# A change to a kernel

A Trainium2 kernel in Tile. Each change is traced through the code before it is run; then its result is given, and at the end why.

## The inputs

From the reference program:

~~~python
D_MODEL = 1024
BATCH = 1
SEQ = 1024
DEPTH = 2
HEAD_DIM = 64
A_HEADS = 4
A_WIDTH = A_HEADS * HEAD_DIM
DILATED_PATTERNS = ((128, 1), (512, 4), (2048, 16))
ALIBI_MAX_EXP = 8.0
B_HEADS = 6
B_Q_RANK = 256
B_KV_RANK = 128
B_NOPE = 64
B_ROPE = 32
B_V = 64
B_QK = B_NOPE + B_ROPE
B_WIDTH = B_HEADS * B_V
C_HEADS = 6
C_KV_HEADS = 2
C_WIDTH = C_HEADS * HEAD_DIM
C_KV_WIDTH = C_KV_HEADS * HEAD_DIM
MIX_WIDTH = A_WIDTH + B_WIDTH + C_WIDTH
GRID_W = 64
ROPE_THETA = 10000.0
Q_BLOCK = 128
NORM_EPS = 1e-6
MASK_VALUE = -1e30
IN_SPLITS = (A_WIDTH, A_WIDTH, A_WIDTH, A_WIDTH,
             B_Q_RANK, B_KV_RANK, B_ROPE, B_WIDTH,
             C_WIDTH, C_KV_WIDTH, C_KV_WIDTH, C_WIDTH)
IN_COLS = sum(IN_SPLITS)
kernel_name = 'hybrid_dilated_mla_axial_gqa_encoder'
_drawn_inputs = setup_inputs
def setup_inputs(seed: int = 0) -> dict:
    key = jax.random.key(seed)
    ks = jax.random.split(key, 16)
    def nrm(k, shape, scale):
        return jax.random.normal(k, shape, jnp.float32) * scale
    def gain(k, shape):
        return 1.0 + 0.02 * jax.random.normal(k, shape, jnp.float32)
    return {
        'x': jax.random.normal(ks[0], (BATCH, SEQ, D_MODEL), jnp.float32),
        'norm_g': gain(ks[1], (DEPTH, D_MODEL)),
        'w_in': nrm(ks[2], (DEPTH, D_MODEL, IN_COLS), D_MODEL ** -0.5),
        'a_q_norm_g': gain(ks[3], (DEPTH, HEAD_DIM)),
        'a_k_norm_g': gain(ks[4], (DEPTH, HEAD_DIM)),
        'b_q_lat_norm_g': gain(ks[5], (DEPTH, B_Q_RANK)),
        'b_kv_lat_norm_g': gain(ks[6], (DEPTH, B_KV_RANK)),
        'w_b_q_up': nrm(ks[7], (DEPTH, B_Q_RANK, B_HEADS * B_QK), B_Q_RANK ** -0.5),
        'w_b_kv_up': nrm(ks[8], (DEPTH, B_KV_RANK, B_HEADS * (B_NOPE + B_V)), B_KV_RANK ** -0.5),
        'b_q_norm_g': gain(ks[9], (DEPTH, B_QK)),
        'b_k_norm_g': gain(ks[10], (DEPTH, B_QK)),
        'c_q_norm_g': gain(ks[11], (DEPTH, HEAD_DIM)),
        'c_k_norm_g': gain(ks[12], (DEPTH, HEAD_DIM)),
        'w_out': nrm(ks[13], (DEPTH, MIX_WIDTH, D_MODEL), MIX_WIDTH ** -0.5),
    }
def setup_inputs(seed=0):
    import zlib
    import numpy as np
    out = dict(_drawn_inputs(seed))
    spreads = {}
    factors = {'norm_g': 8.0,
     'a_q_norm_g': 8.0,
     'a_k_norm_g': 8.0,
     'b_q_lat_norm_g': 8.0,
     'b_kv_lat_norm_g': 8.0,
     'b_q_norm_g': 8.0,
     'b_k_norm_g': 8.0,
     'c_q_norm_g': 8.0,
     'c_k_norm_g': 8.0}
    for name, (base, spread) in spreads.items():
        noise = np.random.default_rng([zlib.crc32(name.encode()), seed]).standard_normal(out[name].shape)
        drawn = base * np.exp(spread * noise) if base else spread * noise
        out[name] = jnp.asarray(drawn.astype(out[name].dtype))
    for name, factor in factors.items():
        out[name] = (out[name] * factor).astype(out[name].dtype)
    return out
~~~

## The kernel

This version passes the check below. Parts that the changes do not touch are left out, as marked.

~~~python
import math
from contextlib import ExitStack
import concourse.bass as bass
import concourse.tile as tile
from concourse import mybir
from concourse._compat import with_exitstack
F32 = mybir.dt.float32
F32R = mybir.dt.float32r
I32 = mybir.dt.int32
AF = mybir.ActivationFunctionType
ALU = mybir.AluOpType
AX = mybir.AxisListType
P = 128
SEQ = 1024
NCH = SEQ // P
DEPTH = 2
EPS = 1e-6
RSQRT_SEED = 0x5F3759DF
LAT = 416
BQK = 96
AH, BH, CH = 4, 6, 6
N_U = 29
@with_exitstack
def hybrid_encoder(
    ctx: ExitStack,
    tc: tile.TileContext,
    x_t, norm_g, w_lat, w_v, w_a, w_c, w_g, w_q_up, w_kv_up, w_out,
    a_g, lat_g, b_g, c_g,
    ident_in, cosc_in, sinc_in, cosb_in, sinb_in, bias_in,
    out_t,
):
    nc = tc.nc
    V, G, A, T = nc.vector, nc.gpsimd, nc.scalar, nc.tensor
    cp = ctx.enter_context(tc.tile_pool(name="consts", bufs=1))
    sp = ctx.enter_context(tc.tile_pool(name="work", bufs=1))
    pp = ctx.enter_context(tc.tile_pool(name="psum", bufs=2, space=bass.MemoryType.PSUM))
    dp = ctx.enter_context(tc.tile_pool(name="scratch", bufs=1, space=bass.MemoryType.DRAM))
    ctx.enter_context(tc.manual_schedule())
    uid = [0]
    def nm(s):
        uid[0] += 1
        return f"{s}_{uid[0]}"
    def U(dt=F32, shape=(P, SEQ)):
        return sp.tile(list(shape), dt, tag="U", name=nm("u"), bufs=N_U)
    def QB(dt=F32, shape=(P, 1152)):
        return sp.tile(list(shape), dt, tag="QB", name=nm("qb"), bufs=8)
    def H(dt=F32, shape=(P, 512)):
        return sp.tile(list(shape), dt, tag="H", name=nm("h"), bufs=6)
    def WR(dt=F32, shape=(P, 512)):
        return sp.tile(list(shape), dt, tag="Wr", name=nm("wr"), bufs=3)
    def WH(shape=(P, 512)):
        return sp.tile(list(shape), F32R, tag="Wh", name=nm("wh"), bufs=4)
    def WL(shape=(P, 512)):
        return sp.tile(list(shape), F32R, tag="Wl", name=nm("wl"), bufs=4)
    def SM(n, tag="sm", bufs=1, dt=F32):
        return sp.tile([P, n], dt, tag=tag, name=nm(tag), bufs=bufs)
    def PS():
        return pp.tile([P, 1024], F32, tag="S", name=nm("S"), bufs=2)
    def PT():
        return pp.tile([P, 512], F32, tag="T", name=nm("T"), bufs=4)
    def PA():
        return pp.tile([P, 512], F32, tag="T", name=nm("acc"), bufs=4)
    def f32(ap):
        return ap.bitcast(F32)
    ident = cp.tile([P, P], F32, name="ident")
    nc.sync.dma_start(ident, ident_in)
    ones = cp.tile([P, P], F32, name="ones")
    V.memset(ones, 1.0)
    cosc = cp.tile([P, NCH, 64], F32, name="cosc")
    sinc = cp.tile([P, NCH, 64], F32, name="sinc")
    cosb = cp.tile([P, NCH, 32], F32, name="cosb")
    sinb = cp.tile([P, NCH, 32], F32, name="sinb")
    def load_tables():
        nc.sync.dma_start(cosb, cosb_in)
        nc.sync.dma_start(sinb, sinb_in)
        nc.sync.dma_start(cosc, cosc_in)
        nc.sync.dma_start(sinc, sinc_in)
    def rsqrt(x, n, tag):
        y = SM(n, tag + "y", 2)
        a = SM(n, tag + "a", 1)
        yi, xi = y.bitcast(I32), x.bitcast(I32)
        V.tensor_scalar(yi, xi, 1, None, ALU.logical_shift_right)
        V.tensor_scalar(yi, yi, -1, RSQRT_SEED, ALU.mult, ALU.add)
        for _ in range(3):
            V.tensor_tensor(a, y, y, ALU.mult)
            V.scalar_tensor_tensor(a, a, -0.5, x, ALU.mult, ALU.mult)
            V.scalar_tensor_tensor(y, a, 1.5, y, ALU.add, ALU.mult)
        return y
    def head_factors(ss, reps, n, r, r2, tag):
        m = NCH * reps
        t = SM(m, tag + "t", 1)
        if r is None:
            V.tensor_scalar(t, ss, 1.0 / n, EPS, ALU.mult, ALU.add)
            return rsqrt(t, m, tag)
        tv = t.rearrange("p (c h) -> p c h", h=reps)
        V.tensor_tensor(tv, ss.rearrange("p (c h) -> p c h", h=reps),
                        r2.unsqueeze(2).to_broadcast([P, NCH, reps]), ALU.mult)
        V.tensor_scalar(t, t, 1.0 / n, EPS, ALU.mult, ALU.add)
        y = rsqrt(t, m, tag)
        yv = y.rearrange("p (c h) -> p c h", h=reps)
        V.tensor_tensor(yv, yv, r.unsqueeze(2).to_broadcast([P, NCH, reps]), ALU.mult)
        return y
    flip = [0]
    def split(raw, hi, lo, eng=None):
        A.activation(hi, raw, AF.Copy)
        if eng is None:
            flip[0] ^= 1
            eng = V if flip[0] else G
        eng.tensor_tensor(lo, raw, f32(hi), ALU.subtract)
    class Stream:
        def __init__(self):
            self.todo, self.ready = [], []
        def add(self, src, shape, wide=False):
            self.todo.append((src, shape, wide))
        def fetch(self, depth):
            while self.todo and self.todo[0] and len(self.ready) < depth:
                src, shape, wide = self.todo.pop(0)
                n = math.prod(shape[1:])
                raw = WR()[:, :n]
                if wide:
                    both = QB(F32R)
                    hi, lo = both[:, :n], both[:, n:2 * n]
                else:
                    hi, lo = WH()[:, :n], WL()[:, :n]
                view = raw
                if len(shape) == 3:
                    view = raw.rearrange("p (k c) -> p k c", c=shape[2])
                nc.sync.dma_start(view, src)
                split(raw, hi, lo)
                self.ready.append((hi, lo))
        def hold(self):
            self.todo.append(None)
        def go_on(self):
            assert self.todo.pop(0) is None
        def next(self, depth=3):
            self.fetch(1)
            piece = self.ready.pop(0)
            self.fetch(depth)
            return piece
    ws = Stream()
    def x_prepare(k, x32, g_sb, xh, xl, ss):
        hi, lo = U(F32R), U(F32R)
        A.activation(hi, x32, AF.Copy, scale=g_sb[:, k:k + 1])
        V.scalar_tensor_tensor(lo, x32, g_sb[:, k:k + 1], f32(hi), ALU.mult, ALU.subtract)
        xh.append(hi)
        xl.append(lo)
        if k == 0:
            A.activation(ss, x32, AF.Square)
        else:
            sq = QB()[:, :SEQ]
            A.activation(sq, x32, AF.Square)
            G.tensor_tensor(ss, ss, sq, ALU.add)
    def banks8():
        t0, t1, a0, a1 = PT(), PT(), PA(), PA()
        s0, s1 = PS(), PS()
        return [t0, t1, a0, a1, s0[:, :512], s0[:, 512:], s1[:, :512], s1[:, 512:]]
    def project(n, xh, xl, before=None, depth=3):
        bk = banks8()
        for k in range(8):
            if before is not None:
                before(k)
            wh, wl = ws.next(depth)
            for c in range(NCH):
                o = bk[c][:, :n]
                s = slice(c * P, (c + 1) * P)
                T.matmul(o, xh[k][:, s], wh, start=(k == 0), stop=False)
                T.matmul(o, xl[k][:, s], wh, start=False, stop=False)
                T.matmul(o, xh[k][:, s], wl, start=False, stop=(k == 7))
        return bk
    x_scr = dp.tile([SEQ, SEQ], F32, name="x_scr")
    def load_gains(l):
        g = {}
        g["x"] = sp.tile([P, 8], F32, tag="gx", name=nm("gx"), bufs=2)
        nc.sync.dma_start(g["x"], norm_g[l])
        return g
    def load_gains2(l, g):
        g["lat"] = sp.tile([P, 3], F32, tag="glat", name=nm("glat"), bufs=1)
        nc.sync.dma_start(g["lat"], lat_g[l])
        ga = sp.tile([P, 2], F32, tag="ga", name=nm("ga"), bufs=1)
        for half in range(2):
            nc.sync.dma_start(ga[64 * half:64 * half + 64, :], a_g[l].rearrange("t d -> d t"))
        gaq = sp.tile([P, 1], F32, tag="gaq", name=nm("gaq"), bufs=1)
        V.tensor_scalar(gaq, ga[:, 0:1], 0.125, None, ALU.mult)
        g["aq"], g["ak"] = gaq, ga[:, 1:2]
        gb = sp.tile([P, 2], F32, tag="gb", name=nm("gb"), bufs=1)
        V.memset(gb, 1.0)
        nc.sync.dma_start(gb[0:64, :], b_g[l, :, 0:64].rearrange("t d -> d t"))
        gbq = sp.tile([P, 1], F32, tag="gbq", name=nm("gbq"), bufs=1)
        V.tensor_scalar(gbq, gb[:, 0:1], BQK ** -0.5, None, ALU.mult)
        g["bq"], g["bk"] = gbq, gb[:, 1:2]
        gpe = sp.tile([P, 2, 32], F32, tag="gpe", name=nm("gpe"), bufs=1)
        nc.sync.dma_start(gpe, b_g[l, :, 64:96].partition_broadcast(P))
        g["pe"] = gpe
        gc2 = H()[:, :128].rearrange("p (t d) -> p t d", t=2)
        nc.sync.dma_start(gc2, c_g[l].partition_broadcast(P))
        gc = sp.tile([P, 8, 64], F32, tag="gc", name=nm("gc"), bufs=1)
        V.tensor_scalar(gc[:, 0:6, :], gc2[:, 0:1, :].to_broadcast([P, 6, 64]), 0.125, None, ALU.mult)
        V.tensor_copy(gc[:, 6:8, :], gc2[:, 1:2, :].to_broadcast([P, 2, 64]))
        g["c"] = gc
    state = {}
    stores = []
    def later(f):
        stores.append(f)
    def flush(keep=2):
        while len(stores) > keep:
            stores.pop(0)()
    def layer(l, xh, xl, ss, g, bg_x):
        qk_a = dp.tile([2, 4, P, SEQ], F32, name=nm("qk_a"))
        qk_c = dp.tile([2, 4, P, SEQ], F32, name=nm("qk_c"))
        va = dp.tile([SEQ, AH, P], F32, name=nm("va"))
        vc = dp.tile([SEQ, 2, P], F32, name=nm("vc"))
        vb = dp.tile([SEQ, BH, P], F32, name=nm("vb"))
        gates = dp.tile([8, P, SEQ], F32, name=nm("gates"))
        stats2 = dp.tile([AH, 2, SEQ], F32, name=nm("stats2"))
        scale2 = dp.tile([AH, SEQ], F32, name=nm("scale2"))
        bk = project(LAT, xh, xl, bg_x)
        rawl = []
        ssq = SM(NCH, "ssq")
        sskv = SM(NCH, "sskv")
        for c in range(NCH):
            if c % 2 == 0:
                rawl.append(U(F32, (P, 2, LAT)))
            A.activation(rawl[-1][:, c % 2, :], bk[c][:, :LAT], AF.Copy)
        if l == 0:
            load_tables()
        load_gains2(l, g)
        ps = PT()
        for c in range(NCH):
            T.matmul(ps[:, c:c + 1], ss[:, c * P:(c + 1) * P], ones[:, 0:1], start=True, stop=True)
        rt = SM(NCH, "rt")
        V.tensor_scalar(rt, ps[:, :NCH], 1.0 / SEQ, EPS, ALU.mult, ALU.add)
        r = rsqrt(rt, NCH, "r")
        r2 = SM(NCH, "r2")
        V.tensor_tensor(r2, r, r, ALU.mult)
        for c in range(NCH):
            src = rawl[c // 2][:, c % 2, :]
            junk = H()
            A.activation(junk[:, 0:256], src[:, 0:256], AF.Square, accum_out=ssq[:, c:c + 1])
            A.activation(junk[:, 256:384], src[:, 256:384], AF.Square, accum_out=sskv[:, c:c + 1])
        fq = head_factors(ssq, 1, 256, r, r2, "fq")
        fkv = head_factors(sskv, 1, 128, r, r2, "fkv")
        for c in range(NCH):
            src = rawl[c // 2][:, c % 2, :]
            V.tensor_scalar(src[:, 0:256], src[:, 0:256], fq[:, c:c + 1], None, ALU.mult)
            V.tensor_scalar(src[:, 256:384], src[:, 256:384], fkv[:, c:c + 1], None, ALU.mult)
        kpe = sp.tile([P, NCH, 32], F32, tag="kpe", name=nm("kpe"), bufs=1)
        for c in range(NCH):
            V.tensor_scalar(kpe[:, c, :], rawl[c // 2][:, c % 2, 384:416], r[:, c:c + 1], None, ALU.mult)
        uph, upl = [], []
        for k in range(2):
            hi, lo = U(F32R), U(F32R)
            for half in range(2):
                raw = WR()[:, :288]
                s = slice(half * 288, half * 288 + 288)
                nc.sync.dma_start(raw, w_q_up[l, k, :, s])
                split(raw, hi[:, s], lo[:, s])
            uph.append(hi)
            upl.append(lo)
        bkv = project(384, xh, xl)
        lat_h, lat_l = [], []
        def v_evac(c):
            vt = QB(F32R)[:, :768].rearrange("p (h e) -> p h e", e=P)
            src = bkv[c][:, :384].rearrange("p (h d) -> p h d", d=64)
            A.activation(vt[:, :, 0:64], src, AF.Copy, scale=r[:, c:c + 1])
            V.scalar_tensor_tensor(vt[:, :, 64:128], src, r[:, c:c + 1], f32(vt[:, :, 0:64]), ALU.mult, ALU.subtract)
            later(lambda: nc.sync.dma_start(va[c * P:(c + 1) * P], f32(vt[:, 0:4, :])))
            later(lambda: nc.sync.dma_start(vc[c * P:(c + 1) * P], f32(vt[:, 4:6, :])))
        def lat_turn(part):
            hi, lo = U(F32R), U(F32R)
            lat_h.append(hi)
            lat_l.append(lo)
            for half in range(2):
                ps = PT()
                for i in range(4):
                    c = 4 * half + i
                    T.transpose(ps[:, i * P:(i + 1) * P],
                                rawl[c // 2][:, c % 2, part * P:(part + 1) * P], ident)
                s = slice(half * 512, half * 512 + 512)
                A.activation(hi[:, s], ps, AF.Copy, scale=g["lat"][:, part:part + 1])
                V.scalar_tensor_tensor(lo[:, s], ps, g["lat"][:, part:part + 1], f32(hi[:, s]),
                                       ALU.mult, ALU.subtract)
        for c in range(NCH):
            v_evac(c)
# ... lines 284 to 287 left out
        for half in range(2):
            raw = WR()[:, :384]
            s = slice(half * 384, half * 384 + 384)
            nc.sync.dma_start(raw, w_kv_up[l, :, s])
            split(raw, kvh[:, s], kvl[:, s])
        ws.fetch(2)
        qraw = [QB(F32, (P, 2, 576)) for _ in range(4)]
        kraw = [QB(F32, (P, 2, 576)) for _ in range(4)]
# ... lines 296 to 307 left out
        for c in range(NCH):
            s = slice(c * P, (c + 1) * P)
            pk, pv = PT(), PA()
            for o, w in ((pk[:, :384], slice(0, 384)), (pv[:, :384], slice(384, 768))):
                T.matmul(o, lat_h[2][:, s], kvh[:, w], start=True, stop=False)
                T.matmul(o, lat_l[2][:, s], kvh[:, w], start=False, stop=False)
                T.matmul(o, lat_h[2][:, s], kvl[:, w], start=False, stop=True)
            kv3 = kraw[c // 2][:, c % 2, :].rearrange("p (h d) -> p h d", d=BQK)
            A.activation(kv3[:, :, 0:64], pk[:, :384].rearrange("p (h d) -> p h d", d=64), AF.Copy)
# ... lines 317 to 319 left out
            A.activation(vt[:, :, 0:64], pv3, AF.Copy)
            V.tensor_tensor(vt[:, :, 64:128], pv3, f32(vt[:, :, 0:64]), ALU.subtract)
            later(lambda c=c, vt=vt: nc.sync.dma_start(vb[c * P:(c + 1) * P], f32(vt)))
        tasks = []
        credit = [0.0]
        def run(us, turns=True):
            credit[0] += us
            i = 0
            while i < len(tasks) and credit[0] >= tasks[i][0]:
# ... lines 329 to 331 left out
                flush()
                cost, f, _ = tasks.pop(i)
                credit[0] -= cost
                f()
            if not tasks:
                credit[0] = 0.0
        def task(cost, f, on_pe=False):
            tasks.append((cost, f, on_pe))
# ... lines 340 to 342 left out
        def b_stat(t, c):
            raw = (qraw, kraw)[t][c // 2][:, c % 2, :]
            sq = U()[:, :576]
            A.activation(sq, raw, AF.Square)
            V.tensor_reduce(ssb4[:, t, c, :], sq.rearrange("p (h d) -> p h d", d=BQK), op=ALU.add, axis=AX.X)
        def b_factor():
            t = SM(2 * NCH * BH, "bt")
            V.tensor_scalar(t, ssb, 1.0 / BQK, EPS, ALU.mult, ALU.add)
            bf["f"] = rsqrt(t, 2 * NCH * BH, "fb").rearrange("p (t c h) -> p t c h", t=2, h=BH)
        def b_norm(t, j):
            raw = (qraw, kraw)[t][j]
            v = raw.rearrange("p c (h d) -> p (c h) d", d=BQK)
            f = bf["f"][:, t, 2 * j:2 * j + 2, :].rearrange("p c h -> p (c h)")
            (G if t else V).tensor_tensor(v, v, f.unsqueeze(2).to_broadcast([P, 2 * BH, BQK]), ALU.mult)
        def b_rope(t, j):
            raw = (qraw, kraw)[t][j]
            v = raw.rearrange("p c (h d) -> p c h d", d=BQK)
            t1 = H()[:, :384].rearrange("p (c h d) -> p c h d", c=2, h=BH)
            t2 = H()[:, :384].rearrange("p (c h d) -> p c h d", c=2, h=BH)
# ... lines 362 to 367 left out
            for hf in range(2):
                o = slice(16 * hf, 16 * hf + 16)
                i = slice(64 + 16 * (1 - hf), 64 + 16 * (1 - hf) + 16)
                V.tensor_tensor(t2[:, :, :, o], v[:, :, :, i],
                                sinb[:, tab, o].unsqueeze(2).to_broadcast([P, 2, BH, 16]), ALU.mult)
            V.tensor_tensor(pe, t1, t2, ALU.add)
        for t in (0, 1):
            for c in range(NCH):
# ... lines 376 to 383 left out
        def evac_raw(bk):
            tiles = []
            for c in range(NCH):
                if c % 2 == 0:
                    tiles.append(U(F32, (P, 2, 512)))
                A.activation(tiles[-1][:, c % 2, :], bk[c], AF.Copy)
            return tiles
        def turn(raw, dst, first, half, gg):
            ps = PS()
            for x in range(2):
                for i in range(4):
                    c = 4 * half + i
                    o = x * 512 + i * P
                    T.transpose(ps[:, o:o + P],
                                raw[c // 2][:, c % 2, (first + x) * P:(first + x + 1) * P], ident)
            hi, lo = U(F32R), U(F32R)
            if gg is None:
                A.activation(hi, ps, AF.Copy)
# ... lines 402 to 406 left out
            for i, t in enumerate((hi, lo)):
                later(lambda i=i, t=t: nc.sync.dma_start(
                    dst[i, first:first + 2, :, s].rearrange("a p s -> p a s"), f32(t).rearrange("p (a s) -> p a s", a=2)))
        def hd_stat(raw, dst, j):
            sq = U()
            A.activation(sq, raw[j].rearrange("p c n -> p (c n)"), AF.Square)
            V.tensor_reduce(dst[:, 16 * j:16 * j + 16], sq.rearrange("p (h d) -> p h d", d=64), op=ALU.add, axis=AX.X)
# ... lines 414 to 416 left out
        def c_factor():
            cf["f"] = head_factors(ssc, 8, 64, r, r2, "fa")
        def c_norm(j):
            v = craw[j].rearrange("p c (h d) -> p (c h) d", d=64)
            V.tensor_tensor(v, v, cf["f"][:, 16 * j:16 * j + 16].unsqueeze(2).to_broadcast([P, 16, 64]), ALU.mult)
            G.tensor_tensor(craw[j], craw[j],
                            g["c"].rearrange("p h d -> p (h d)").unsqueeze(1).to_broadcast([P, 2, 512]), ALU.mult)
# ... lines 424 to 442 left out
        for half in range(2):
# ... lines 444 to 448 left out
        def a_factor():
            af["f"] = head_factors(ssa, 8, 64, r, r2, "fa")
        def a_norm(j):
            v = araw[j].rearrange("p c (h d) -> p (c h) d", d=64)
            V.tensor_tensor(v, v, af["f"][:, 16 * j:16 * j + 16].unsqueeze(2).to_broadcast([P, 16, 64]), ALU.mult)
# ... lines 454 to 458 left out
        for half in range(2):
# ... lines 460 to 462 left out
        ps = PS()
# ... lines 464 to 490 left out
        yh, yl = [None] * 8, [None] * 8
        pairs = {}
        heads = [("b", h) for h in range(BH)] + [("c", h) for h in range(CH)]
        QT, KT, VT, TAB = {}, {}, {}, {}
# ... lines 495 to 510 left out
        LO, HI = slice(0, 64), slice(64, 128)
        def q_load(src, hd, first):
            n = hd[1]
            t = QT[hd] = U(F32R)
            rows = slice(64 * (n % 2), 64 * (n % 2) + 64)
            for i, half in enumerate((LO, HI)):
                nc.sync.dma_start(f32(t[half, :]), src[i, first + n // 2, rows, :])
        def k_load(src, hd, first):
            n = hd[1]
            rows = slice(64 * (n % 2), 64 * (n % 2) + 64)
            KT[hd] = [(QB(F32R)[:, :SEQ] if hd[0] == "a" else U(F32R)) for _ in range(2)]
            for i in range(2):
                for half in (LO, HI):
                    nc.sync.dma_start(f32(KT[hd][i][half, :]), src[i, first + n // 2, rows, :])
        def v_load(src, hd):
            kind, h = hd
            t = (QB if kind == "c" else U)(F32R)[:, :SEQ].rearrange("p (c e) -> p c e", e=P)
            VT[hd] = t
            nc.sync.dma_start(f32(t), src[:, h, :].rearrange("(c p) e -> p c e", p=P))
        def v_block(hd, j):
            kind, h = hd
            return VT[hd if kind == "b" else ("c", h // 3)][:, j, :]
# ... lines 533 to 550 left out
        def soft(hd, c):
            ps, nmax = Sx.pop((hd, c))
            p = U()
            den = SM(1, "den", 6)
            A.activation(p, ps, AF.Exp, bias=nmax, accum_out=den)
            Pt[hd, c] = (p, den)
        def norm(hd, c):
            p, den = Pt[hd, c]
            rec = SM(1, "rec", 6)
            V.reciprocal(rec, den)
            G.tensor_scalar(p, p, rec, 1.0, ALU.mult, ALU.mult)
        accs, PTs = {}, {}
        def split_pt(ps):
            ph, pl = WH(), WL()
            A.activation(ph, ps, AF.Copy)
            V.tensor_tensor(pl, ps, f32(ph), ALU.subtract)
            return ph, pl
        def tv_t(hd, half, j):
            ps = PT()
            for i in range(4):
                T.transpose(ps[:, i * P:(i + 1) * P], Pt[hd, 4 * half + i][0][:, j * P:(j + 1) * P], ident)
            PTs[hd, half, j] = split_pt(ps)
            if j == 7:
                for i in range(4):
                    Pt.pop((hd, 4 * half + i))
        def tv_v(hd, half, j):
            if j == 0:
                accs[hd, half] = PA()
            acc = accs[hd, half]
            ph, pl = PTs.pop((hd, half, j))
            w = v_block(hd, j)
            T.matmul(acc, w, ph, start=(j == 0), stop=False)
            T.matmul(acc, w, pl, start=False, stop=(j == 7))
        def feat(hd):
            kind, h = hd
            n = h + {"a": 0, "b": AH, "c": AH + BH}[kind]
            return n // 2, n % 2
        def gate_load(fc):
            gt = U()
            nc.sync.dma_start(gt, gates[fc])
            pairs[fc] = [U(), gt]
        def fin_gate(fc, half):
            y, gt = pairs[fc]
            w = slice(half * 512, half * 512 + 512)
            G.tensor_tensor(y[:, w], y[:, w], gt[:, w], ALU.mult)
        def fin_split(fc, half):
            y, _ = pairs[fc]
            w = slice(half * 512, half * 512 + 512)
            if half == 0:
                yh[fc], yl[fc] = U(F32R), U(F32R)
            else:
                pairs.pop(fc)
            A.activation(yh[fc][:, w], y[:, w], AF.Copy)
            G.tensor_tensor(yl[fc][:, w], y[:, w], f32(yh[fc][:, w]), ALU.subtract)
        def tv_end(hd, half):
            acc = accs.pop((hd, half))
            fc, par = feat(hd)
            if fc not in pairs:
                gate_load(fc)
            rows = slice(64 * par, 64 * par + 64)
            y = pairs[fc][0]
            t0, t1 = H(), H()
            A.activation(t0[rows], acc[LO], AF.Copy)
            A.activation(t1[rows], acc[HI], AF.Copy)
            G.tensor_tensor(y[rows, half * 512:half * 512 + 512], t0[rows], t1[rows], ALU.add)
        Vs, Vcl, Sa, Pa, Xa, Xe = {}, {}, {}, {}, {}, {}
        def a_load_v(h):
            vs = QB(F32R)[:, :1152].rearrange("p (b e) -> p b e", e=P)
            nc.sync.dma_start(f32(vs[0:64, 0, :]), va[0:64, h, :])
            nc.sync.dma_start(f32(vs[:, 1:8, :]), va[64:960, h, :].rearrange("(b p) e -> p b e", p=P))
            nc.sync.dma_start(f32(vs[0:64, 8, :]), va[960:1024, h, :])
            vcl = QB(F32R)[:, :SEQ].rearrange("p (r s e) -> p r s e", r=4, s=2)
            for rr in range(4):
                nc.sync.dma_start(f32(vcl[:, rr]), va[:, h, :].rearrange("(s p r) e -> r p s e", p=P, r=4)[rr])
            Vs[h], Vcl[h] = vs, vcl.rearrange("p r s e -> p (r s) e")
        def a_load_tab(h):
            tab = sp.tile([P, 768], F32, tag="tab", name=nm("tab"), bufs=2)
            nc.sync.dma_start(tab, bias_in[h])
            TAB[h] = tab
        def a_win(n):
            k0 = 128 * n - 64
            return k0, (64 if n == 0 else 0), (192 if n == 7 else 256)
        def a_s(h, m):
            if m == 0:
                Xa[h] = sp.tile([P, 2, 24], F32, tag="st", name=nm("st"), bufs=3)
            ps = PS()
            pt = Pa[h, m] = U(F32, (P, 2, 512))
            q = QT["a", h]
            kh, kl = KT["a", h]
            for n in (2 * m, 2 * m + 1):
                o = ps[:, 512 * (n % 2):512 * (n % 2) + 512]
                k0, a, b = a_win(n)
                qt = q[:, n * P:(n + 1) * P]
                T.matmul(o[:, a:b], qt, kh[:, k0 + a:k0 + b], start=True, stop=False)
                T.matmul(o[:, a:b], qt, kl[:, k0 + a:k0 + b], start=False, stop=True)
                sub = 128 * (n % 2)
                qs = q.rearrange("p (i r) -> p r i", r=4)[:, m, sub:sub + 128]
                ks = [k.rearrange("p (i r) -> p r i", r=4)[:, m, :] for k in (kh, kl)]
                T.matmul(o[:, 256:512], qs, ks[0], start=True, stop=False)
                T.matmul(o[:, 256:512], qs, ks[1], start=False, stop=True)
            nmx = Xa[h][:, 0]
            tab = TAB[h]
            for n in (2 * m, 2 * m + 1):
# ... lines 654 to 656 left out
                V.tensor_tensor_reduce(p[:, a:b], o[:, a:b], tab[:, a:b], -1.0, 1e30,
                                       ALU.add, ALU.min, nmx[:, n:n + 1])
                t0 = 256 + 256 * (n % 2)
                V.tensor_tensor_reduce(p[:, 256:512], o[:, 256:512], tab[:, t0:t0 + 256], -1.0, 1e30,
                                       ALU.add, ALU.min, nmx[:, 16 + n:17 + n])
        def a_exp(h, n):
            _, a, b = a_win(n)
            pt = Pa[h, n // 2][:, n % 2, :]
            nmx, den = Xa[h][:, 0], Xa[h][:, 1]
            A.activation(pt[:, a:b], pt[:, a:b], AF.Exp, bias=nmx[:, n:n + 1], scale=-1.0,
                         accum_out=den[:, n:n + 1])
            A.activation(pt[:, 256:512], pt[:, 256:512], AF.Exp, bias=nmx[:, 16 + n:17 + n], scale=-1.0,
                         accum_out=den[:, 16 + n:17 + n])
        def a_x1(h):
            st = Xa[h]
            dst = stats2[h].rearrange("t (s p r) -> p t r s", p=P, r=4)
            for i in range(2):
                nc.sync.dma_start(dst[:, i], st[:, i, 16:24].rearrange("p (r s) -> p r s", s=2))
            for i in range(2):
                nc.sync.dma_start(st[:, i, 8:16], stats2[h, i].rearrange("(c p) -> p c", p=P))
        def a_x2(h):
            st = Xa[h]
            mm, e = SM(8, "mm", 2), SM(16, "e", 2)
            ev = e.rearrange("p (w c) -> p w c", w=2)
            V.tensor_tensor(mm, st[:, 0, 0:8], st[:, 0, 8:16], ALU.min)
            V.tensor_tensor(ev, mm.unsqueeze(1).to_broadcast([P, 2, 8]),
                            st[:, 0, 0:16].rearrange("p (w c) -> p w c", w=2), ALU.subtract)
            Xe[h] = e
        def a_x3(h):
            A.activation(Xe[h], Xe[h], AF.Exp)
        def a_x4(h):
            st, e = Xa[h], Xe.pop(h)
            ev = e.rearrange("p (w c) -> p w c", w=2)
            t, rc = SM(16, "t", 2), SM(8, "rc", 2)
            V.tensor_tensor(t, st[:, 1, 0:16], e, ALU.mult)
            V.tensor_tensor(rc, t[:, 0:8], t[:, 8:16], ALU.add)
            V.reciprocal(rc, rc)
            sc, s2c = SM(16, "sc", 2), SM(8, "s2c", 2)
# ... lines 695 to 699 left out
        def a_norm_w(h, n):
            pt = Pa[h, n // 2][:, n % 2, :]
            a, b = (64 if n == 0 else 0), (192 if n == 7 else 256)
            G.tensor_scalar(pt[:, a:b], pt[:, a:b], Xa[h][0][:, n:n + 1], 1.0, ALU.mult, ALU.mult)
        def a_norm_c(h, n):
            pt = Pa[h, n // 2][:, n % 2, :]
            G.tensor_scalar(pt[:, 256:512], pt[:, 256:512], Xa[h][1][:, n:n + 1], 1.0, ALU.mult, ALU.mult)
        def a_t(h, i):
            ps = PT()
            def pw(n):
                return Pa[h, n // 2][:, n % 2, :]
# ... lines 711 to 727 left out
            for rows, cols in ((slice(0, P), slice(0, 256)), (LO, slice(256, 512))):
                A.activation(ph[rows, cols], ps[rows, cols], AF.Copy)
                V.tensor_tensor(pl[rows, cols], ps[rows, cols], f32(ph[rows, cols]), ALU.subtract)
            PTs["a", h, i] = (ph, pl)
        def a_v(h, i):
            ph, pl = PTs.pop(("a", h, i))
            if i < 4:
                if i % 2 == 0:
# ... lines 736 to 749 left out
                accs["a", h, 1] = PA()
            def mm(half, q0, w, rows, cols, start=False, stop=False):
                o = accs["a", h, half][LO, q0 * P:q0 * P + (cols.stop - cols.start)]
                T.matmul(o, w[rows, LO], ph[rows, cols], start=start, stop=False, skip_group_check=True)
                T.matmul(o, w[rows, LO], pl[rows, cols], start=False, stop=False, skip_group_check=True)
                T.matmul(o, w[rows, HI], ph[rows, cols], start=False, stop=stop, skip_group_check=True)
            full = slice(0, P)
            if i == 4:
                mm(0, 0, Vs[h][:, 1, :], full, slice(0, 256), start=True)
                mm(0, 1, Vs[h][:, 2, :], full, slice(256, 512))
            elif i == 5:
                mm(0, 2, Vs[h][:, 3, :], full, slice(0, 256))
                mm(0, 3, Vs[h][:, 4, :], full, slice(256, 384))
                mm(1, 0, Vs[h][:, 4, :], full, slice(384, 512), start=True)
            elif i == 6:
                mm(1, 0, Vs[h][:, 5, :], full, slice(0, 256))
                mm(1, 1, Vs[h][:, 6, :], full, slice(256, 512))
            else:
                mm(0, 0, Vs[h][:, 0, :], LO, slice(256, 384), stop=True)
                mm(1, 2, Vs[h][:, 7, :], full, slice(0, 256))
                mm(1, 3, Vs[h][:, 8, :], LO, slice(384, 512), stop=True)
                a_end(h, 0, 0)
                a_end(h, 1, 1)
                for n in range(4):
                    Pa.pop((h, n))
        a_parts = {}
        def a_end(h, what, half):
            acc = accs.pop(("a", h, what))
            fc, par = feat(("a", h))
            if fc not in pairs:
                gate_load(fc)
            rows = slice(64 * par, 64 * par + 64)
            y = pairs[fc][0]
            if what == "c":
                yv = y.rearrange("p (i r) -> p r i", r=4)[rows, 2 * half:2 * half + 2, :]
                A.activation(yv, acc[LO].rearrange("p (r i) -> p r i", r=2), AF.Copy)
            else:
                yv = y[rows, half * 512:half * 512 + 512]
                V.tensor_tensor(yv, acc[LO], yv, ALU.add)
        base_a = 16 * BH
        LAG_D = 12
        AS0, AX2, AT0 = -17, 5, 1
        start = {hd: 16 * i + (8 * AH + AT0 if hd[0] == "c" else 0) for i, hd in enumerate(heads)}
        at_slot = {}
        def put(s, f, pri=5):
            at_slot.setdefault(s, []).append((pri, len(at_slot.get(s, [])), f))
        for i, hd in enumerate(heads):
            for c in range(NCH):
                s = start[hd] + 2 * c - LAG_D
                put(s, lambda hd=hd, c=c: qk(hd, c), 4)
                put(s + 2, lambda hd=hd, c=c: soft(hd, c), 3)
                put(s + 4, lambda hd=hd, c=c: norm(hd, c), 0)
        last_dense = base_a - 2 - LAG_D
        def a_slot(k):
            return base_a + AS0 + 2 * k
        for h in range(AH):
            for m in range(4):
                s = a_slot(4 * h + m)
                put(s, lambda h=h, m=m: a_s(h, m), 4)
                put(s + 1, lambda h=h, m=m: a_exp(h, 2 * m), 3)
                put(s + 2, lambda h=h, m=m: a_exp(h, 2 * m + 1), 3)
            s = a_slot(4 * h + 3) + 1
            put(s + 2, lambda h=h: a_x1(h), 6)
            put(s + AX2, lambda h=h: a_x2(h), 6)
            put(s + AX2 + 1, lambda h=h: a_x3(h), 0)
            put(s + AX2 + 2, lambda h=h: a_x4(h), 0)
            t0 = base_a + AT0 + 8 * h
            for n in range(8):
                put(t0 - 1 + n // 2, lambda h=h, n=n: a_norm_c(h, n), 6)
            for i, ns in enumerate(((0, 1, 2), (3, 4), (5, 6), (7,))):
                for n in ns:
                    put(t0 + 2 + i, lambda h=h, n=n: a_norm_w(h, n), 6)
        for i, hd in enumerate(heads):
            for half in range(2):
                for j in range(8):
                    s = start[hd] + 8 * half + j
                    put(s, lambda hd=hd, half=half, j=j: tv_t(hd, half, j), 1)
                    put(s + 1, lambda hd=hd, half=half, j=j: tv_v(hd, half, j), 5)
                s = start[hd] + 8 * half + 9
                put(s, lambda hd=hd, half=half: tv_end(hd, half), 2)
                fc, par = feat(hd)
                if par:
                    put(s + 2, lambda fc=fc, half=half: fin_gate(fc, half), 6)
                    put(s + 4, lambda fc=fc, half=half: fin_split(fc, half), 6)
        for h in range(AH):
            for i in range(8):
                s = base_a + AT0 + 8 * h + i
                put(s, lambda h=h, i=i: a_t(h, i), 1)
                put(s + 1, lambda h=h, i=i: a_v(h, i), 5)
            if h % 2:
                for half in range(2):
                    put(base_a + AT0 + 8 * h + 10 + half, lambda h=h, half=half: fin_gate(h // 2, half), 6)
                    put(base_a + AT0 + 8 * h + 12 + half, lambda h=h, half=half: fin_split(h // 2, half), 6)
        turns = (-21, -19, -17, -13)
        for i, hd in enumerate(heads):
            kind, h = hd
            s = start[hd]
            if kind == "b":
                put(s - 18 if h else s - 6, lambda hd=hd: v_load(vb, hd), 8)
                for t in (0, 1):
                    for half in range(2):
                        put(s + turns[2 * t + half], lambda h=h, t=t, half=half: b_prep(h, t, half), 7)
                continue
            put(s - 22, lambda hd=hd: q_load(qk_c, hd, 0), 8)
            if h % 3 == 0:
                put(s - 20, lambda h=h: k_load(qk_c, ("c", h // 3), 3), 8)
                put(s - 18, lambda h=h: v_load(vc, ("c", h // 3)), 8)
        for h in range(AH):
            s = a_slot(4 * h)
            put(s - 8, lambda h=h: q_load(qk_a, ("a", h), 0), 8)
            put(s - 7, lambda h=h: k_load(qk_a, ("a", h), 2), 8)
            put(s - 6, lambda h=h: a_load_tab(h), 8)
            put(base_a + AT0 + 8 * h - 8, lambda h=h: a_load_v(h), 8)
        def slot(s):
            for _, _, f in sorted(at_slot.pop(s, []), key=lambda e: e[:2]):
                f()
        def slots(upto):
            while state["slot"] < upto:
                slot(state["slot"])
                state["slot"] += 1
        state["slot"] = min(at_slot)
        def hook(m, k):
            slots(8 * (m - 7) + k - 9 + state["lead"])
        state["lead"] = 0
        for m in range(4, 8):
            gate(m, hook)
        run(1e9)
        flush(0)
        end = max(at_slot)
        put(end - 12, ws.go_on, 9)
        for i in range(3):
            put(end - 12 + 2 * i, lambda i=i: ws.fetch(i + 1), 9)
        slots(end + 1)
        nxh, nxl = [], []
        nss = QB()[:, :SEQ] if l + 1 < DEPTH else None
        ng = load_gains(l + 1) if l + 1 < DEPTH else None
        def out_part(ps, w2, ks):
            for k in ks:
                wh, wl = w2[k // 4]
                w = slice((k % 4) * P, (k % 4) * P + P)
                for half in range(2):
                    s = slice(half * 512, half * 512 + 512)
                    T.matmul(ps[:, s], wh[:, w], yh[k][:, s], start=(k == 0), stop=False)
                    T.matmul(ps[:, s], wh[:, w], yl[k][:, s], start=False, stop=False)
                    T.matmul(ps[:, s], wl[:, w], yh[k][:, s], start=False, stop=(k == 7))
        def out_end(m, ps):
            xr = QB()[:, :SEQ]
            nc.sync.dma_start(xr, x_t[m * P:(m + 1) * P, :] if l == 0 else x_scr[m * P:(m + 1) * P, :])
            V.tensor_tensor(xr, ps, xr, ALU.add)
            if l + 1 < DEPTH:
                nc.sync.dma_start(x_scr[m * P:(m + 1) * P, :], xr)
                x_prepare(m, xr, ng["x"], nxh, nxl, nss)
            else:
                nc.sync.dma_start(out_t[m * P:(m + 1) * P, :], xr)
        ps0, ps1 = PS(), PS()
        w0 = [ws.next(), ws.next()]
        out_part(ps0, w0, range(0, 7))
        w1 = [ws.next(), ws.next()]
        out_part(ps1, w1, range(0, 7))
        out_part(ps0, w0, [7])
        out_end(0, ps0)
        out_part(ps1, w1, [7])
        out_end(1, ps1)
        for m in range(2, 8):
            ps = PS()
            out_part(ps, [ws.next(), ws.next()], range(8))
            out_end(m, ps)
        return nxh, nxl, nss, ng
    for l in range(DEPTH):
        for k in range(8):
            ws.add(w_lat[l, k * P:(k + 1) * P, :], (P, LAT))
        for k in range(8):
            ws.add(w_v[l, k * P:(k + 1) * P, :], (P, 384))
        for k in range(8):
            ws.add(w_c[l, k * P:(k + 1) * P, :], (P, 512))
        for k in range(8):
            ws.add(w_a[l, k * P:(k + 1) * P, :], (P, 512))
        for m in range(8):
            for kh in range(2):
                ws.add(w_g[l, m, :, 4 * kh:4 * kh + 4, :], (P, 4, P))
        ws.hold()
        for m in range(8):
            for kh in (0, 1):
                ws.add(w_out[l, m, :, 4 * kh:4 * kh + 4, :], (P, 4, P), True)
    g = load_gains(0)
    xh, xl = [], []
    ss = QB()[:, :SEQ]
    loaded = []
    def x_load(k):
        while len(loaded) < min(k + 3, 8):
            i = len(loaded)
            t = QB()[:, :SEQ]
            nc.sync.dma_start(t, x_t[i * P:(i + 1) * P, :])
            loaded.append(t)
    def bring(k):
        x_load(k)
        while len(xh) < min(k + 2, 8):
            i = len(xh)
            x_prepare(i, loaded[i], g["x"], xh, xl, ss)
    for l in range(DEPTH):
        xh, xl, ss, g = layer(l, xh, xl, ss, g, bring if l == 0 else None)
_INS = ["x_t", "norm_g", "w_lat", "w_v", "w_a", "w_c", "w_g", "w_q_up", "w_kv_up", "w_out",
        "a_g", "lat_g", "b_g", "c_g", "ident", "cosc", "sinc", "cosb", "sinb", "bias"]
def _tables():
    import numpy as np
    t = np.arange(SEQ, dtype=np.float32)
    freqs = np.float32(10000.0) ** (np.float32(-2.0) * np.arange(16, dtype=np.float32) / np.float32(32))
    def rot(pos):
        ang = pos[:, None] * freqs[None, :]
        c, s = np.cos(ang), np.sin(ang)
        return np.concatenate([c, c], 1), np.concatenate([-s, s], 1)
    def lay(a):
        return np.ascontiguousarray(a.reshape(NCH, P, -1).transpose(1, 0, 2).astype(np.float32))
    cb, sb = rot(t)
    cr, sr = rot(np.floor(t / 64).astype(np.float32))
    cc, sc = rot(np.mod(t, 64).astype(np.float32))
    cosc = np.concatenate([cr, cc], 1)
    sinc = np.concatenate([sr, sc], 1)
    bias = np.full((AH, P, 768), -1e30, np.float32)
    q = np.arange(P)[:, None]
    k = np.arange(256)[None, :]
    for h in range(AH):
        slope = 2.0 ** (-8.0 * (h + 1) / AH)
# ... lines 973 to 981 left out
def _layout(x, norm_g, w_in, a_q_norm_g, a_k_norm_g, b_q_lat_norm_g, b_kv_lat_norm_g,
            w_b_q_up, w_b_kv_up, b_q_norm_g, b_k_norm_g, c_q_norm_g, c_k_norm_g, w_out):
    import numpy as np
    L = DEPTH
    w_in = np.asarray(w_in)
    w_out = np.asarray(w_out)
    kv = np.asarray(w_b_kv_up).reshape(L, P, BH, 2, 64).transpose(0, 1, 3, 2, 4).reshape(L, P, 768)
    gcols = np.concatenate([w_in[:, :, 768:1024], w_in[:, :, 1440:1824], w_in[:, :, 2464:2848]], 2)
    def blocks(w):
        return w.reshape(L, 8, P, 8, P).transpose(0, 3, 2, 1, 4)
    lat = np.concatenate([np.asarray(b_q_lat_norm_g), np.asarray(b_kv_lat_norm_g)], 1)
    d = dict(
        x_t=np.asarray(x)[0].T,
        norm_g=np.asarray(norm_g).reshape(L, 8, P).transpose(0, 2, 1),
        w_lat=w_in[:, :, 1024:1440],
# ... lines 997 to 1001 left out
        w_kv_up=kv,
        w_out=blocks(w_out),
        a_g=np.stack([np.asarray(a_q_norm_g), np.asarray(a_k_norm_g)], 1),
        lat_g=lat.reshape(L, 3, P).transpose(0, 2, 1),
# ... lines 1006 to 1010 left out
def kernel(**inputs):
# ... lines 1012 to 1016 left out
    for name, a in _layout(**inputs).items():
        arrays[f"in_{name}_dram"] = a
        args.append(nc.dram_tensor(f"in_{name}_dram", a.shape, mybir.dt.from_np(a.dtype), kind="ExternalInput").ap())
    args.append(nc.dram_tensor("out_0_dram", (SEQ, SEQ), F32, kind="ExternalOutput").ap())
    with tile.TileContext(nc) as tc:
        hybrid_encoder(tc, *args)
    r = run_bass_kernel_spmd(nc, [arrays], core_ids=[0])
    return np.ascontiguousarray(r.results[0]["out_0_dram"].T).reshape(1, SEQ, SEQ)
~~~

## The check

Each version is built for the chip and then run in the instruction-level simulator with its race detector on. The run must end, and the outputs must be finite and agree with the reference within bounds. A version can fail by a data race, a semaphore race, a deadlock, NaN or inf, wrong values, a read of memory that it has not written, or a refusal by the build. The simulator fills memory that was never written with NaN and refuses most reads of bytes that still belong to an earlier tile. Tile gives a tile its slot at its first write; tiles of one tag take their slots in the order in which the code first writes them, while other ready work may be reordered; a deadlock over slots is found when the kernel is built. The race detector takes semaphore waits and drains, with what follows from them, as order. Queue order serves between TensorE's matmuls and transposes, except in the row-tile case below; on another engine it does not order a compute instruction's write after an earlier compute instruction's read, whatever the distance. It also counts as data races, when nothing orders them, two engines on one PSUM bank and 32-partition quadrant, reads included; two matmuls from different row tiles of one tiling mode into one bank and quadrant; and two Pool instructions in which different Q7 cores both read or both write the same 16 partitions, the cores being counted from each operand's start partition. A wait on an engine's compute instruction covers its earlier compute instructions. Most reads of SBUF or PSUM bytes last written under another tensor's name are refused, padding included.

## Change 1, to the kernel above

~~~diff
--- before.py
+++ after.py
@@ -20,6 +20,7 @@
 BQK = 96
 AH, BH, CH = 4, 6, 6
 N_U = 29
+OUT_EARLY, OUT_LATE = (2, 5), ((0, 2), (5, 8))
 @with_exitstack
 def hybrid_encoder(
     ctx: ExitStack,
@@ -211,6 +212,7 @@
         vc = dp.tile([SEQ, 2, P], F32, name=nm("vc"))
         vb = dp.tile([SEQ, BH, P], F32, name=nm("vb"))
         gates = dp.tile([8, P, SEQ], F32, name=nm("gates"))
+        x_part = dp.tile([SEQ, SEQ], F32, name=nm("x_part"))
         stats2 = dp.tile([AH, 2, SEQ], F32, name=nm("stats2"))
         scale2 = dp.tile([AH, SEQ], F32, name=nm("scale2"))
         bk = project(LAT, xh, xl, bg_x)
@@ -786,6 +788,38 @@
             else:
                 yv = y[rows, half * 512:half * 512 + 512]
                 V.tensor_tensor(yv, acc[LO], yv, ALU.add)
+        Fw, Fx, Fp = {}, {}, {}
+        def f_load(m):
+            a, b = OUT_EARLY
+            n = (b - a) * P
+            raw = WR()[:, :n]
+            hi, lo = H(F32R)[:, :n], H(F32R)[:, :n]
+            nc.sync.dma_start(raw.rearrange("p (k c) -> p k c", c=P), w_out[l, m, :, a:b, :])
+            G.tensor_scalar(hi, raw, 1.0, 1.0, ALU.mult, ALU.mult)
+            G.tensor_tensor(lo, raw, f32(hi), ALU.subtract)
+            Fw[m] = (hi, lo)
+        def f_x(m):
+            t = U()
+            src = x_t if l == 0 else x_scr
+            nc.sync.dma_start(t, src[m * P:(m + 1) * P, :])
+            Fx[m] = t
+        def f_mm(m, half, i):
+            a, b = OUT_EARLY
+            if i == 0:
+                Fp[m, half] = PT()
+            ps = Fp[m, half]
+            hi, lo = Fw[m]
+            k = a + i
+            w = slice(i * P, i * P + P)
+            s = slice(half * 512, half * 512 + 512)
+            T.matmul(ps, hi[:, w], yh[k][:, s], start=(i == 0), stop=False)
+            T.matmul(ps, hi[:, w], yl[k][:, s], start=False, stop=False)
+            T.matmul(ps, lo[:, w], yh[k][:, s], start=False, stop=(k == b - 1))
+        def f_add(m, half):
+            t = Fx[m][:, half * 512:half * 512 + 512]
+            V.tensor_tensor(t, Fp.pop((m, half)), t, ALU.add)
+        def f_store(m):
+            nc.sync.dma_start(x_part[m * P:(m + 1) * P, :], Fx.pop(m))
         base_a = 16 * BH
         LAG_D = 12
         AS0, AX2, AT0 = -17, 5, 1
@@ -840,6 +874,19 @@
                 for half in range(2):
                     put(base_a + AT0 + 8 * h + 10 + half, lambda h=h, half=half: fin_gate(h // 2, half), 6)
                     put(base_a + AT0 + 8 * h + 12 + half, lambda h=h, half=half: fin_split(h // 2, half), 6)
+        F0, FN, FP = 6, 2, 4
+        n_early = OUT_EARLY[1] - OUT_EARLY[0]
+        for m in range(8):
+            for half in range(2):
+                s = base_a + F0 + FN * (2 * m + half)
+                if half == 0:
+                    put(s - 6, lambda m=m: f_load(m), 9)
+                    put(s - 4, lambda m=m: f_x(m), 9)
+                for i in range(n_early):
+                    put(s + i * FN // n_early, lambda m=m, half=half, i=i: f_mm(m, half, i), FP)
+                put(s + FN, lambda m=m, half=half: f_add(m, half), 6)
+                if half:
+                    put(s + FN + 2, lambda m=m: f_store(m), 9)
         turns = (-21, -19, -17, -13)
         for i, hd in enumerate(heads):
             kind, h = hd
@@ -885,8 +932,9 @@
         ng = load_gains(l + 1) if l + 1 < DEPTH else None
         def out_part(ps, w2, ks):
             for k in ks:
-                wh, wl = w2[k // 4]
-                w = slice((k % 4) * P, (k % 4) * P + P)
+                wh, wl = w2[0 if k < 2 else 1]
+                first = OUT_LATE[0 if k < 2 else 1][0]
+                w = slice((k - first) * P, (k - first) * P + P)
                 for half in range(2):
                     s = slice(half * 512, half * 512 + 512)
                     T.matmul(ps[:, s], wh[:, w], yh[k][:, s], start=(k == 0), stop=False)
@@ -894,25 +942,26 @@
                     T.matmul(ps[:, s], wl[:, w], yh[k][:, s], start=False, stop=(k == 7))
         def out_end(m, ps):
             xr = QB()[:, :SEQ]
-            nc.sync.dma_start(xr, x_t[m * P:(m + 1) * P, :] if l == 0 else x_scr[m * P:(m + 1) * P, :])
+            nc.sync.dma_start(xr, x_part[m * P:(m + 1) * P, :])
             V.tensor_tensor(xr, ps, xr, ALU.add)
             if l + 1 < DEPTH:
                 nc.sync.dma_start(x_scr[m * P:(m + 1) * P, :], xr)
                 x_prepare(m, xr, ng["x"], nxh, nxl, nss)
             else:
                 nc.sync.dma_start(out_t[m * P:(m + 1) * P, :], xr)
+        late = [k for a, b in OUT_LATE for k in range(a, b)]
         ps0, ps1 = PS(), PS()
         w0 = [ws.next(), ws.next()]
-        out_part(ps0, w0, range(0, 7))
+        out_part(ps0, w0, late[:-1])
         w1 = [ws.next(), ws.next()]
-        out_part(ps1, w1, range(0, 7))
+        out_part(ps1, w1, late[:-1])
         out_part(ps0, w0, [7])
         out_end(0, ps0)
         out_part(ps1, w1, [7])
         out_end(1, ps1)
         for m in range(2, 8):
             ps = PS()
-            out_part(ps, [ws.next(), ws.next()], range(8))
+            out_part(ps, [ws.next(), ws.next()], late)
             out_end(m, ps)
         return nxh, nxl, nss, ng
     for l in range(DEPTH):
@@ -929,8 +978,8 @@
                 ws.add(w_g[l, m, :, 4 * kh:4 * kh + 4, :], (P, 4, P))
         ws.hold()
         for m in range(8):
-            for kh in (0, 1):
-                ws.add(w_out[l, m, :, 4 * kh:4 * kh + 4, :], (P, 4, P), True)
+            for a, b in OUT_LATE:
+                ws.add(w_out[l, m, :, a:b, :], (P, b - a, P), True)
     g = load_gains(0)
     xh, xl = [], []
     ss = QB()[:, :SEQ]
~~~

### Trace

1. Hunks in order.
- Constants: `OUT_EARLY` = (2, 5), `OUT_LATE` = ((0, 2), (5, 8)).
- `x_part`: a DRAM tile [1024, 1024], one per layer by `nm`.
- `f_load`: one `WR` tile, two `H` tiles (F32R), two Pool ops. `f_x`: a `U` tile, a DMA. `f_mm`: a `PT` bank (tag T, 4 bufs), 9 matmuls per half. `f_add`: VectorE, PSUM plus SBUF. `f_store`: DMA to `x_part`.
- Schedule: `f_load` at slot 96+4m, `f_x` at 98+4m, `f_mm` at 102+4m and 104+4m, `f_add` two slots later, `f_store` at 108+4m.
- `out_part`: new piece and column index. `out_end`: reads `x_part`. `late` list. The stream now adds slices of width 2 and 3.

2. Are all eight feature chunks summed once? Early has k = 2, 3, 4. `late` = [0, 1, 5, 6, 7]. For k=0,1 the piece is `w2[0]`, first=0, columns 0..255; for k=5,6,7 it is `w2[1]`, first=5, columns 0..383. The stream adds (0,2), then (5,8), so two `ws.next()` per m match, 16 pieces in all. `late[:-1]` is [0,1,5,6], then [7]; start falls on k==0, stop on k==7. Wide pieces take 2n = 512 or 768 of QB's 1152 columns. The count and order of QB tiles stay as they were. The sums are complete.

3. Does `f_mm` run before yh[2..4] exist? `feat` sends b heads n=4..9 to chunks 2, 3, 4. The last b head starts at 80: `fin_split(4, 0)` is put at 80+9+4=93, `fin_split(4, 1)` at 101. First `f_mm(0,0,·)`: i=0 at 102, i=1 at 102+2//3=102, i=2 (k=4) at 102+4//3=103. Half 1, k=4 is at 105. Each is emitted after its writer; Tile derives the waits.

4. Weights: `f_load(0)` at slot 96 precedes 102. `w_out[l, m, :, 2:5, :]` is [128, 3, 128] and the raw view is 384 columns as (3,128). `hi[:, i*P:...]` is chunk 2+i. The stationary and moving orientation is that of `out_part`.

5. Can tag H (6 bufs) run out in code order? f0 at 96 takes 2; `tv_end` of the last b head at 97 takes 2 and frees them; f1 at 100; f2 at 104 (priority 9), while f0 lives until `f_mm(0,1,2)` at 105. Live: f0, f1, f2 = 6, which fits exactly if f2 takes the slots that `tv_end` freed. Would a strict ring give f2 the slots of f0 and wait on a later instruction? The allocator serves from a free pool; tag U already mixes tiles such as `yh`, which live to the layer's end, with one-slot tiles. f3 at 108 comes after f0's end at 105. f7 ends at 133; the next `tv_end` (first c head, start 129) is at 138. The printed H users in rope preparation run at 67 or earlier. No seventh H is wanted.

6. Tag T, 4 banks. `a_t(h,i)` is at 97+8h+i, priority 1, its bank read out in the same call; `a_v(h,i)` at 98+8h+i, priority 5; `f_mm` priority 4, `f_add` priority 6.
Slot 102: Fp(0,0), then a0: 2.
Slot 104: `a_t` makes 4 (Fp00, a0, a1, ps); ps is drained; `f_mm(0,1,0)` makes 4 again; then `f_add(0,0)` frees one.
Slot 105: Fp01, a0, a1, ps: 4; `a_v(0,7)` ends both accumulators.
Slot 110, a middle trip: Fp11 from 108, Fp20 at priority 4, then `a_v(1,4)` takes one: 3, with the ps of `a_t(1,5)` already drained.
Slot 112: Fp20, a0, a1 plus ps, then plus Fp21: 4 each.
Slot 130: Fp61, Fp70, the c head's accumulator: 3. The class accumulators are in partly omitted lines; the single key popped by `a_end(h, "c", ...)` and re-entered at i=2 points to one at a time, so slots 106 to 109 stay at 4 or under. Every needed release is earlier in code order.

7. Tag U, 29 bufs; `f_x` adds up to three (98+4m to 108+4m).
Slot 101: Pa 12, a's QT 2, yh/yl 6, pairs of chunks 4 and 0: 3, Fx 1 = 24.
Slot 109: Pa 12, QT a 1, yh/yl 6, pair 2, c's QT 1 and KT 2, Fx 2 = 26.
Slot 115: Pa 8, 6, pairs 4, c 3, Fx 3 = 24.
Slot 126: Pa 3, yh/yl 8, pair 2, QT 2, KT 2, Pt 4, Fx 3 = 24.
Slot 133: Pt 8, yh/yl 10, pair 1, QT and KT 3, Fx 1 = 23.
Some Pa end slots rest on the omitted part of `a_t`; counting them a slot or two longer adds one or two. The tag keeps room.

8. Tag WR: `ws` stands at its `None` until slot end-12 = 218, so f_load's raw tile meets three idle slots.

9. Cross-engine waits: T needs f_load's Pool ops, emitted six slots earlier, and those need only a DMA and freed slots. Sync's `f_store` at 108+4m waits on `f_add` at 106+4m or earlier. No cycle forms.

10. Legality. `V.tensor_tensor(t, Fp, t, ALU.add)`: one PSUM input, which the Trainium skill's PSUM page allows, fp32 out to SBUF. Pool ops touch SBUF only. `G.tensor_scalar(hi, raw, 1.0, 1.0, ...)` into F32R: does Pool round on output? `split` already has Pool writing an F32R `lo`; the output is converted to its own dtype. Were hi left unrounded, lo would be zero and the error of the order of one fp32r rounding; the Trainium skill does not say. This is a residual doubt, not a fault.

11. DRAM: in layer 1 `f_x` reads x_scr rows all written by layer 0's `out_end`, and layer 1 writes none. `x_part` row block m is written whole by `f_store(m)`, at latest slot 136, before `slots(end + 1)` ends; `out_end` reads it afterwards under the same tile. The Trainium skill's DMA page says a dependent DMA must wait on the earlier semaphore, which Tile supplies for a tracked DRAM tile, as with `x_scr`. Both halves of Fx[m] receive their add before the store (104+4m, 106+4m against 108+4m).

12. PSUM neighbours: `f_add` on VectorE reads a bank that no other live tile shares, since each PT is one 2 KiB bank. All the new matmuls use the whole array, so row tiles do not arise.

13. Weighing: sums complete, producers earlier in code, tags H and T exactly full but never over. The riskiest new access is the bank taken by `f_mm(0,1,0)` at slot 104, closed by the drain of `a_t(0,7)` at priority 1 of that slot. The version should be expected to pass, with slot pressure as the main doubt and Pool's rounding the second.

Verdict before the run: it passes the check (chance of passing: 80 in 100).

### Result

The version passed the check.

## Why change 1 passed

A near version deadlocked:

~~~text
DeadlockException: Deadlock detected!
Tile h_1187_5221 (needed by I-5224, InstTensorTensor from kernel.py::799) is waiting for a slot of tag 'H' of pool 'work' (bufs=6); all of that tag's slots are held by h_1154_5063, h_1156_5066, h_1157_5067, h_1172_5143, h_1184_5217, h_1186_5220.
If the tiles on a line above must be live at the same time, raise bufs= for their tag or give some of them another tag.
  line 1068, in kernel: with tile.TileContext(nc) as tc:
~~~

From that version to this one:

~~~diff
--- before.py
+++ after.py
@@ -799,8 +799,9 @@
             G.tensor_tensor(lo, raw, f32(hi), ALU.subtract)
             Fw[m] = (hi, lo)
-        def f_x(m, half):
-            t = Fx[m, half] = H()
+        def f_x(m):
+            t = U()
             src = x_t if l == 0 else x_scr
-            nc.sync.dma_start(t, src[m * P:(m + 1) * P, half * 512:half * 512 + 512])
+            nc.sync.dma_start(t, src[m * P:(m + 1) * P, :])
+            Fx[m] = t
         def f_mm(m, half, i):
             a, b = OUT_EARLY
@@ -816,8 +817,8 @@
             T.matmul(ps, lo[:, w], yh[k][:, s], start=False, stop=(k == b - 1))
         def f_add(m, half):
-            t = Fx[m, half]
+            t = Fx[m][:, half * 512:half * 512 + 512]
             V.tensor_tensor(t, Fp.pop((m, half)), t, ALU.add)
-        def f_store(m, half):
-            nc.sync.dma_start(x_part[m * P:(m + 1) * P, half * 512:half * 512 + 512], Fx.pop((m, half)))
+        def f_store(m):
+            nc.sync.dma_start(x_part[m * P:(m + 1) * P, :], Fx.pop(m))
         base_a = 16 * BH
         LAG_D = 12
@@ -881,9 +882,10 @@
                 if half == 0:
                     put(s - 6, lambda m=m: f_load(m), 9)
-                put(s - 4, lambda m=m, half=half: f_x(m, half), 9)
+                    put(s - 4, lambda m=m: f_x(m), 9)
                 for i in range(n_early):
                     put(s + i * FN // n_early, lambda m=m, half=half, i=i: f_mm(m, half, i), FP)
                 put(s + FN, lambda m=m, half=half: f_add(m, half), 6)
-                put(s + FN + 2, lambda m=m, half=half: f_store(m, half), 9)
+                if half:
+                    put(s + FN + 2, lambda m=m: f_store(m), 9)
         turns = (-21, -19, -17, -13)
         for i, hd in enumerate(heads):
~~~

The tightest place is tag `H`, `bufs=6`. Here, after `tv_end` at slot 97, `f_load` alone uses it in the overlap: `hi` and `lo` come at slot 96+4m, and their last reader is `f_mm(m, 1, 2)` at 105+4m. When load 2 arrives at 104, loads 0, 1 and 2 hold exactly six. `t = U()` in `f_x` keeps the residual out.

In the near version `t = Fx[m, half] = H()` added half rows, held from 98+4m or 100+4m until their stores at 106+4m or 108+4m. Demand exceeded six. The name order fits h_1154 as `f_x(0,1)`, h_1156 and h_1157 as load 1, h_1172 and h_1184 as `f_x(1,0)` and `f_x(1,1)`, and h_1186 as the `hi` of load 2. The blocked write is its `lo`, `G.tensor_tensor(lo, raw, f32(hi), ALU.subtract)`.

Likely the cycle closes on two queues: Pool stands at `lo` with later `a_norm_c` behind it, so TensorE cannot reach load 1's last matmul; the sync queue stands at `f_x(2,0)`, ahead of the store that would free `f_x(0,1)`. The message names the holders, not this chain.

The deciding rule, from the message, is that a tile needs a free slot of its tag. A slot deadlock yields no program.

The trace in hindsight. The forecast was right. Step 5 decided it: six `H` tiles live at slot 104, with load 0 released at 105, and tags U and T stay within their slots (24, 26, 24, 24, 23 for U; at most four banks for T).

The pass shows that load 2 of step 5 found its slots without a cycle; by itself it does not tell a free pool from a strict ring that waits for load 0's end at 105. It does settle step 10's doubt for the simulator: `hi` written by Pool into F32R gives values within bounds; a chip was not run. The single class accumulator of step 6 and the end slots of `Pa` in step 7 rested on left-out lines of `a_v` and `a_t`.

To carry over. When work is spread into an existing slot schedule, count for each shared tag every tile from first write to last reader, and check that no release stands behind the waiting write on its own or a dependent queue.
